# A change to a kernel

A Trainium2 kernel in raw Bass. Each change is traced through the code before it is run; then its result is given, and at the end why.

## The inputs

From the reference program:

~~~python
D_MODEL = 1024
BATCH = 1
SEQ = 1024
DEPTH = 2
N_MIXERS = 2
GRID_W = 64
N_MEM = 256
MEM_HEADS = 4
MEM_DH = 64
MEM_W = MEM_HEADS * MEM_DH
NA_HEADS = 12
NA_DH = 64
NA_W = NA_HEADS * NA_DH
WIN_H_MAX = 8
WIN_W = 16
ML_HEADS = 4
ML_DH = 192
ML_W = ML_HEADS * ML_DH
CONV_K = 5
CHUNK = 128
MIX_W = NA_W + MEM_W
N_EXPERTS = 16
N_GROUPS = 4
EXPERTS_PER_GROUP = N_EXPERTS // N_GROUPS
TOP_K = 2
D_EXPERT = 512
MOE_BLOCK = 128
ALPHA = (2 * DEPTH) ** 0.25
BETA = (8 * DEPTH) ** -0.25
LN_EPS = 1e-5
CHUNK_2 = 64
Q_BLOCK = 128
EPS = 1e-6
ROPE_THETA = 10000.0
RET_HEADS = 4
RET_HEAD_DIM = 64
RET_WIDTH = RET_HEADS * RET_HEAD_DIM
MLA_HEADS = 8
MLA_NOPE = 64
MLA_ROPE = 32
MLA_V = 64
MLA_WIDTH = MLA_HEADS * MLA_V
MLA_Q_RANK = 256
MLA_KV_RANK = 128
GLA_HEADS = 4
GLA_DK = 32
GLA_DV = 64
GLA_KWIDTH = GLA_HEADS * GLA_DK
GLA_WIDTH = GLA_HEADS * GLA_DV
GLA_GATE_RANK = 16
GLA_TAU = 16.0
MIX_WIDTH = RET_WIDTH + MLA_WIDTH + GLA_WIDTH
_drawn_inputs = setup_inputs
def setup_inputs(seed=0):
    out = dict(first_inputs(seed))
    for name, value in second_inputs(seed + 1).items():
        if name != "x":
            out[name + "_2"] = value
    return out
def setup_inputs(seed=0):
    import zlib
    import numpy as np
    out = dict(_drawn_inputs(seed))
    spreads = {}
    factors = {'mem_ln_g': 3.775,
     'mem_ln_b': 3.294,
     'na_rpb': 4.027,
     'ml_skip': 4.178,
     'norm_w_2': 6.975,
     'ada_b_2': 2.887,
     'mla_q_norm_2': 8.0,
     'w_uq_2': 2.735,
     'mla_kv_norm_2': 8.0,
     'gla_b_g2_2': 8.0,
     'gla_norm_2': 8.0,
     'final_norm_2': 2.885}
    for name, (base, spread) in spreads.items():
        noise = np.random.default_rng([zlib.crc32(name.encode()), seed]).standard_normal(out[name].shape)
        drawn = base * np.exp(spread * noise) if base else spread * noise
        out[name] = jnp.asarray(drawn.astype(out[name].dtype))
    for name, factor in factors.items():
        out[name] = (out[name] * factor).astype(out[name].dtype)
    return out
~~~

## The kernel

This version passes the check below. Parts that the changes do not touch are left out, as marked.

~~~python
from contextlib import contextmanager
import numpy as np
import concourse.bass as bass
from concourse import mybir
F32 = mybir.dt.float32
F32R = mybir.dt.float32r
I32 = mybir.dt.int32
U32 = mybir.dt.uint32
ALU = mybir.AluOpType
ACT = mybir.ActivationFunctionType
AX = mybir.AxisListType
P = 128
D = 1024
SEQ = 1024
# ... lines 15 to 24 left out
MEM_HEADS = 4
HEAD = 64
MEM_W = MEM_HEADS * HEAD
NA_HEADS = 12
NA_W = NA_HEADS * HEAD
PAIRS = NA_HEADS // 2
GRID_W = 64
ROWS = SEQ // GRID_W
WIN_H = 8
# ... lines 34 to 39 stand in the diff
AT_XT = 32 * KB
AT_WORK = 64 * KB
AT_CONST = 182 * KB
class Core:
    def __init__(self, io, mem):
# ... lines 45 to 47 left out
        self.eng, self.sem, self.n = eng, sem, 0
# ... lines 49 to 55 left out
def stage(nc, *names, until_here=()):
    sems = [nc.alloc_semaphore(f"{n}_{nc.next_id()}") for n in names]
    with nc.Block() as block:
        yield block, dict(zip(names, sems))
    nc.clear_and_free_semaphores(sems + list(until_here))
    nc.all_engine_barrier()
# ... lines 62 to 64 left out
    def at(self, name, offset, shape, dtype=F32):
        self.n += 1
        size = int(np.prod(shape[1:])) * 4
        assert offset + size <= 207 * KB, (name, offset, size)
        return self.nc.alloc_sbuf_tensor_at(f"{name}_{self.n}", list(shape), dtype, offset=BASE + offset)
# ... lines 70 to 95 left out
    half = 32
# ... lines 97 to 111 left out
def copy_out(eng, dst, src, scale=None):
    if eng.engine == mybir.EngineType.Activation:
        return eng.activation(dst, src, ACT.Copy, scale=1.0 if scale is None else scale)
# ... lines 115 to 125 left out
        self.whole, self.low, self.high, self.split = whole, low, high, False
def tiles_of(tile):
    return [tile[:, k, :] for k in range(tile.shape[1])]
def project(nc, core, chunks, slots, x, lows=None, highs=None, beside=None, front=None, ahead=0, modulation=None, prefetched=None):
# ... lines 130 to 135 left out
    with stage(nc, "weights_loaded0", "weights_loaded1", "products_ready", "even_emptied", "odd_emptied",
               "x_high", "x_low", "first_high", "first_low", "w_high", "w_low", *(front.SEMAPHORES if front else ()), *(beside.SEMAPHORES if beside else ()),
               *(modulation.SEMAPHORES if modulation else ())) as (block, s):
        loaded = [s["weights_loaded0"], s["weights_loaded1"]]
# ... lines 140 to 144 left out
        def _(sp):
            for c, (view, _) in enumerate(chunks):
                if c == 0 and prefetched:
                    sp.wait_ge(prefetched, 16)
                    sp.sem_inc(loaded[0], 16)
                elif c < ahead:
                    sp.sem_inc(loaded[c % 2], 16)
                else:
                    if c >= 2:
                        sp.wait_ge(s["products_ready"], int(ends[c - 2]))
                    elif c == 1 and front:
                        sp.wait_ge(loaded[0], 16)
                    sp.dma_start(slot(c), view).then_inc(loaded[c % 2], 16)
                if beside and c == 1:
                    beside.load(sp, s)
                if modulation:
                    modulation.load(sp, s, c)
                if beside:
                    beside.store(sp, s, emptied, c)
            if modulation:
                modulation.store(sp, s)
            if beside:
                beside.stored(sp, s)
# ... lines 168 to 237 left out
        def empty(eng, parity, lo=0, hi=len(jobs)):
# ... lines 239 to 303 left out
        def _(act):
            if front:
                front.modulate(act, s)
            if split_x:
                for high, whole in zip(x.high, x.whole):
                    act.activation(high, whole, ACT.Copy).then_inc(s["x_high"], 1)
            if modulation:
                modulation.activate(act, s)
            empty(act, 1)
        if beside and beside.USES_POOL:
            @block.gpsimd
            def _(pool):
                beside.pool(pool, s)
# ... lines 317 to 319 left out
    core.const_table = core.mem.at("consts", AT_CONST, [P, CONST_COLS])
    core.const_end = AT_CONST + (CONST_COLS * 4 + 63) // 64 * 64
    at = 0
    core.c = {}
    for name, v in CONSTS.items():
        core.c[name] = core.const_table[:, at:at + v.shape[1]]
# ... lines 326 to 341 left out
def opening(nc, core, x, first_views, slots, lows, highs):
# ... lines 343 to 346 left out
    rows = m.at("mem_rows", W + 64 * KB, [P, T, D])
# ... lines 348 to 350 left out
    bias = m.at("mem_bias", W + 80 * KB + 64, [P, KT])
# ... lines 352 to 368 left out
    def pieces(n):
        t, k0 = group(n)
# ... lines 371 to 376 left out
    with stage(nc, "ident_loaded", "consts_loaded", "rows_loaded", "gains_loaded", "positions_loaded", "zeroed", "zero_stored", "rpb_stored",
# ... lines 378 to 381 left out
        def _(sp):
# ... lines 383 to 393 left out
            flat = core.rpb_pad.rearrange("h r c -> (h r) c")
# ... lines 395 to 400 left out
            first = GRID_W - WIN_W
# ... lines 402 to 406 left out
        def _(pe):
            pe.wait_ge(s["ident_loaded"], 16)
            for n in range(X_GROUPS):
                t, k0 = group(n)
# ... lines 411 to 418 left out
            for n in range(MEM_GROUPS):
                t, k0 = group(n)
# ... lines 421 to 436 left out
        def _(act):
# ... lines 438 to 443 left out
            for n in range(X_GROUPS):
                t, k0 = group(n)
# ... lines 446 to 451 left out
            for n in range(MEM_GROUPS):
                t, k0 = group(n)
                act.wait_ge(s["mem_turned"], n + 1)
                for k in range(k0, k0 + G):
                    ins = act.activation(rowsT[:, k, t * P:(t + 1) * P], core.bank[n][:, (k - k0) * P:(k - k0 + 1) * P], ACT.Identity,
                                         scale=gain[:, k:k + 1], bias=bias[:, k:k + 1])
# ... lines 458 to 465 left out
        def _(dve):
            step = Steps(dve, s["steps"])
            dve.memset(zero[0:90, :], 0.0).then_inc(s["zeroed"], 1)
# ... lines 469 to 476 left out
            for n in range(X_GROUPS):
                t, k0 = group(n)
# ... lines 479 to 512 left out
        for half in range(SEQ // BANK):
            jobs.append((
                lambda w, x, n=n, half=half: [(w[:, k, c0 + n * width:c0 + (n + 1) * width],
                                               x[k][:, half * BANK:(half + 1) * BANK]) for k in range(KT)],
                (width, BANK), lambda e, ps, n=n, half=half: out(e, ps, n, half)))
    return jobs
# ... lines 519 to 524 stand in the diff
    def __init__(self, core, last_job):
        self.core, self.first_job, self.last_job = core, 0, last_job
        m = core.mem
        self.turned = m.at("rpb_turned", AT_X + 20 * KB, [P, RPB_H, GRID_W])
        self.made = [m.at(f"bias_made{i}", AT_X + 20 * KB + 3840 * (i + 1), [P, RPB_H, GRID_W]) for i in range(2)]
    def load(self, sp, s):
        pass
    def store(self, sp, s, emptied, c):
        pad, span = self.core.rpb_pad, 2 * GRID_W
        if c < PAIRS:
            if c >= 1:
                sp.wait_ge(s["bias_negated"], c)
            for side in range(2):
                src = bass.AP(tensor=pad.tensor, offset=pad.offset + (2 * c + side) * RPB_H * span, ap=[[1, GRID_W], [span, RPB_H], [1, GRID_W]])
# ... lines 539 to 556 stand in the diff
    def pool(self, pool, s):
        for pair in range(PAIRS):
            made = self.made[pair % 2]
            pool.wait_ge(s["bias_negated"], pair + 1)
            for side in range(2):
                left = made[side * GRID_W:(side + 1) * GRID_W, :, 0:GRID_W - WIN_W]
                pool.affine_select(out=left, in_=left, compare_op=ALU.is_ge, fill=BIG, base=WIN_W // 2,
                                   pattern=[[0, RPB_H], [1, GRID_W - WIN_W]], channel_multiplier=-1).then_inc(s["bias_masked"], 1)
            pool.wait_ge(s["bias_masked"], 4 * pair + 2)
            for side in range(2):
                right = made[side * GRID_W:(side + 1) * GRID_W, :, WIN_W:GRID_W]
                pool.affine_select(out=right, in_=right, compare_op=ALU.is_ge, fill=BIG, base=WIN_W // 2 - 1 - WIN_W,
                                   pattern=[[0, RPB_H], [-1, GRID_W - WIN_W]], channel_multiplier=1).then_inc(s["bias_masked"], 1)
NA_GROUPS = ((0, 1, 2, 3), (4, 6, 8, 10), (5, 7, 9, 11), (12, 13, 14, 15))
def neighbourhood(nc, core, qT, kT, v, v_odd, bias, mixT):
    m = core.mem
    units = [(r, pair) for pair in range(PAIRS) for rows in NA_GROUPS for r in rows]
# ... lines 574 to 609 stand in the diff
                sp.dma_start(core.router_b[:, :], broadcast_rows(core.io["router_b"])).then_inc(s["router_loaded"], 16)
# ... lines 611 to 619 stand in the diff
        def _(pe):
            def scores(u):
                if u >= 4:
# ... lines 623 to 641 stand in the diff
                step = (window(rows[-1]) - w0) // (PER - 1) // 2
                if part == 0:
                    pe.wait_ge(s["turned_copied"], PER * (g + 1))
                    if g >= 2:
                        pe.wait_ge(s["rows_copied"], g - 1)
                    if w0 == 1 and pair == 0:
                        pe.wait_ge(s["v_shifted"], 32)
                table = v if w0 % 2 == 0 else v_odd
                CH = KEYS // P
                chunks = list(range(CH + step * (PER - 1)))
                chunks.remove(CH - 1)
                chunks.insert(0, CH - 1)
# ... lines 654 to 675 stand in the diff
                if 2 <= i < U + 2:
                    turn(i - 2)
# ... lines 678 to 729 stand in the diff
    NP = 3
    W = MEM_HEADS * N_MEM
    probs = m.at("ma_probs", base, [P, NP, W])
    probsT = m.at("ma_probsT", base + 12 * KB, [P, 2, W])
    low = m.at("ma_low", core.const_end + 1 * KB, [P, U, MEM_HEADS])
    sums = m.at("ma_sums", core.const_end + 1 * KB + 128, [P, U, MEM_HEADS])
    inv = m.at("ma_inv", core.const_end + 1 * KB + 256, [P, U, MEM_HEADS])
    outs = m.at("ma_outs", core.const_end + 4 * KB, [P, 2, MEM_W])
    s_bank = [core.bank[0:2], core.bank[2:4]]
    t_bank, o_bank = core.bank[4:6], core.bank[6:8]
    CH = N_MEM // P
    with stage(nc, "scores_ready", "lows_ready", "exps_ready", "inverted", "turned", "turned_copied", "values_ready", "out_copied", "out_scaled",
               "out_weights", "early_high", "early_low") as (block, s):
        @block.sync
        def _(sp):
            for dst, view in weights.loads[0]:
                sp.dma_start(dst, view).then_inc(s["out_weights"], 16)
            sp.wait_ge(s["out_weights"], 16 * len(weights.loads[0]))
        @block.tensor
        def _(pe):
            def scores(u):
                if u >= 2:
                    pe.wait_ge(s["exps_ready"], u - 1)
                for h in range(MEM_HEADS):
                    p0 = (h % 2) * HEAD
# ... lines 755 to 757 left out
                mm.then_inc(s["scores_ready"], 1)
            def turn(u):
                pe.wait_ge(s["exps_ready"], u + 1)
                for c in range(MEM_HEADS * CH):
                    if u >= 1 and c % 4 == 0:
                        pe.wait_ge(s["turned_copied"], 2 * (u - 1) + c // 4 + 1)
# ... lines 764 to 766 left out
            def values(u):
                pe.wait_ge(s["turned_copied"], 2 * (u + 1))
# ... lines 769 to 777 left out
                pe.wait_ge(s["inverted"], u + 1)
# ... lines 779 to 783 left out
                mm.then_inc(s["values_ready"], 1)
# ... lines 785 to 792 left out
        def _(dve):
            for i in range(U + 4):
                if i < U:
                    dve.wait_ge(s["scores_ready"], i + 1)
                    for n in range(2):
                        ins = dve.tensor_reduce(low[:, i, n:MEM_HEADS:2], s_bank[i % 2][n][:, :].rearrange("p (h k) -> p h k", h=2), AX.X, ALU.min)
                    ins.then_inc(s["lows_ready"], 1)
                if 1 <= i < U + 1:
                    u = i - 1
                    dve.wait_ge(s["exps_ready"], u + 1)
                    dve.reciprocal(inv[:, u, :], sums[:, u, :]).then_inc(s["inverted"], 1)
                if i >= 4:
                    u = i - 4
                    dve.wait_ge(s["values_ready"], u + 1)
                    dve.tensor_copy(outs[:, u % 2, :], o_bank[u % 2][:, 0:MEM_W]).then_inc(s["out_copied"], 1)
                    dve.wait_ge(s["out_copied"], u + 1)
                    dve.tensor_tensor(outT[:, :, u * P:(u + 1) * P], outs[:, u % 2, :].rearrange("p (c q) -> p c q", q=P),
                                      o_bank[u % 2][:, MEM_W:2 * MEM_W].rearrange("p (c q) -> p c q", q=P), ALU.mult).then_inc(s["out_scaled"], 1)
        @block.scalar
        def _(act):
            for i in range(U + 2):
                if i >= 2:
                    u = i - 2
                    if u >= 2:
                        act.wait_ge(s["values_ready"], u - 1)
                    for n in range(2):
                        act.wait_ge(s["turned"], 2 * u + n + 1)
                        act.activation(probsT[:, u % 2, n * BANK:(n + 1) * BANK], t_bank[n][:, :], ACT.Copy).then_inc(s["turned_copied"], 1)
                if i < U:
                    act.wait_ge(s["lows_ready"], i + 1)
                    if i >= NP:
                        act.wait_ge(s["turned"], 2 * (i - NP + 1))
# ... lines 825 to 828 left out
                    ins.then_inc(s["exps_ready"], 1)
        @block.gpsimd
        def _(pool):
            for k in range(len(early.whole)):
                take_high(pool, early.high[k], early.whole[k]).then_inc(s["early_high"], 1)
                pool.wait_ge(s["early_high"], k + 1)
                leave_low(pool, early.low[k], early.whole[k], early.high[k]).then_inc(s["early_low"], 1)
# ... lines 836 to 840 left out
def na_layer(nc, core):
    m = core.mem
    qm = m.at("na_qm", AT_X + 23 * KB, [P, 2, SEQ])
    qT = m.at("na_qT", AT_WORK + 32 * KB, [P, PAIRS, SEQ])
    kT = m.at("na_kT", AT_WORK + 56 * KB, [P, PAIRS, SEQ])
    v = m.at("na_v", AT_WORK + 80 * KB, [P, TILES, NA_W])
    high_a = m.at("na_x_high", AT_X, [P, 5, SEQ], F32R)
    low = m.at("na_x_low", AT_XT, [P, KT, SEQ], F32R)
    high_b = m.at("na_x_high", AT_WORK + 104 * KB, [P, 3, SEQ], F32R)
    w = rows_of(core.io["na_w_in"][0])
    scale = -(HEAD ** -0.5)
# ... lines 852 to 861 left out
    chunks = [(views[c], feature_jobs(0, 2, P, qk_out(c))) for c in range(6)]
    chunks += [(views[6 + c], token_jobs(0, cols, v_out(c))) for c in range(3)]
    chunks.append((views[9], feature_jobs(0, 2, P, lambda e, ps, n, half: copy_out(e, qm[:, n, half * BANK:(half + 1) * BANK], ps, scale))))
    slots, lows, highs = ring(core, cols)
    x = Halves(None, tiles_of(low), tiles_of(high_a) + tiles_of(high_b))
# ... lines 867 to 874 stand in the diff
    mix = Halves(tiles_of(mixT), tiles_of(m.at("mix_low", AT_XT, [P, KT, SEQ], F32R)), tiles_of(m.at("mix_high", AT_WORK, [P, KT, SEQ], F32R)))
    early = Halves(mix.whole[0:PAIRS], mix.low[0:PAIRS], mix.high[0:PAIRS])
    loads, raws, lows, highs = [], [], [], []
    for half in range(2):
        raw = m.at("w_out", AT_WORK + (32 + 16 * half) * KB, [P, KT, BANK])
# ... lines 880 to 884 left out
    memory_attention(nc, core, qm, mixT[:, PAIRS:KT, :], AT_WORK + 96 * KB, weights, early)
    return mix, weights
def const_table():
    return np.concatenate([CONSTS[k] for k in CONSTS], axis=1)
def make_core(nc, io):
    core = Core(io, Memory(nc))
# ... lines 891 to 897 stand in the diff
    core.gate_rows = nc.dram_tensor("gate_rows", (P, 6, SEQ), F32, kind="Internal").ap()
    place_constants(core)
    core.mem_kT = core.mem.at("mem_kT", core.const_end, [P, 2, N_MEM])
    core.mem_v = core.mem.at("mem_v", core.const_end + 2 * KB, [P, N_MEM // P, MEM_W])
    core.const_end += 4 * KB
    core.router_w = core.mem.at("router_w", core.const_end + 9 * KB, [P, KT, 32])
    core.router_b = core.mem.at("router_b", core.const_end + 10 * KB, [P, N_EXPERTS])
    core.cos = core.mem.at("cos", core.const_end + 2 * KB, [P, TILES, 32])
    core.sin = core.mem.at("sin", core.const_end + 3 * KB, [P, TILES, 32])
    core.rstd = core.mem.at("rstd", core.const_end + 768, [P, TILES])
# ... lines 908 to 914 left out
class Modulation:
# ... lines 916 to 918 left out
    SLOTS = 3
    SUMS = 2
# ... lines 921 to 925 left out
        self.core, self.l, self.pace = core, l, pace
# ... lines 927 to 932 left out
        self.shift, self.scale = self.cols[:, 0:KT], self.cols[:, KT:2 * KT]
        self.gate = m.at("gate", core.const_end + 4 * KB, [P, D])
        self.slots = [m.at(f"ada{i}", slots_at + 8 * i * KB, [P, KT, self.WIDTH]) for i in range(self.SLOTS)]
        self.sums = m.at("ada_sums", sums_at, [P, self.SUMS, self.WIDTH])
# ... lines 937 to 939 left out
    def load(self, sp, s, c):
# ... lines 941 to 947 left out
        first = self.SLOTS + self.pace * (c - 2)
# ... lines 949 to 988 left out
    def add_up(self, pe, s, n):
        for c in self.due.get(n - 2, ()):
            sums, ones = self.sums[:, c % self.SUMS, :], self.core.c["ones"]
# ... lines 992 to 1000 left out
        step = Steps(dve, s["mod_steps"])
# ... lines 1002 to 1004 left out
        step.settle(dve.scalar_tensor_tensor(out=self.scale, in0=self.scale, scalar=1.0, in1=self.w_col[:, :], op0=ALU.add, op1=ALU.mult))
# ... lines 1006 to 1008 left out
def residual_norm(nc, core, x, xT, gain, bias, mix, weights, ln_at, source, spill):
# ... lines 1010 to 1019 left out
    with stage(nc, "vectors_loaded", "weights_loaded", *[f"x_loaded{t}" for t in range(TILES)], "mem_high", "mem_low", "w_high", "w_low", "products_ready",
# ... lines 1021 to 1023 left out
        def _(sp):
            for t in range(TILES):
                sp.dma_start(x[:, t, :], source[t * P:(t + 1) * P, :]).then_inc(s[f"x_loaded{t}"], 16)
            for dst, view in weights.loads[1]:
                sp.dma_start(dst, view).then_inc(s["weights_loaded"], 16)
            sp.dma_start(g_rows[:, :], broadcast_rows(gain)).then_inc(s["vectors_loaded"], 16)
            sp.dma_start(b_rows[:, :], broadcast_rows(bias)).then_inc(s["vectors_loaded"], 16)
            for t in range(TILES):
                sp.wait_ge(s["rows_done"], t + 1)
                sp.dma_start(spill[t * P:(t + 1) * P, :], x[:, t, :]).then_inc(s["rows_stored"], 16)
            sp.wait_ge(s["rows_stored"], 16 * TILES)
        @block.tensor
        def _(pe):
# ... lines 1037 to 1058 left out
            for n in range(2 * TILES):
                t, k0 = n // 2, (n % 2) * 4
# ... lines 1061 to 1072 left out
            inverted = Steps(dve, s["inverted"])
# ... lines 1074 to 1118 left out
        def _(act):
            for half in range(2):
                if half:
                    act.wait_ge(s["weights_loaded"], 16 * len(weights.loads[1]))
                    if weights.shared_high:
                        act.wait_ge(s["products_ready"], TILES)
                for k in range(K):
                    if half == 0 and k >= OWN:
                        act.activation(mix.high[k], mix.whole[k], ACT.Copy).then_inc(s["mem_high"], 1)
                    act.activation(weights.highs[half][k], weights.raws[half][k], ACT.Copy).then_inc(s["w_high"], 1)
            for t in range(TILES):
                act.wait_ge(s["variance_ready"], t + 1)
                act.activation(rstd[:, t:t + 1], mv[:, t, 1:2], ACT.Sqrt, bias=core.c["eps_ln"]).then_inc(s["deviation_ready"], 1)
            for n in range(1, 2 * TILES, 2):
                act.wait_ge(s["turned"], n + 1)
                act.activation(xT[:, 4:8, (n // 2) * P:(n // 2 + 1) * P],
                               core.bank[n % BANKS][:, :].rearrange("p (k q) -> p k q", k=4), ACT.Copy).then_inc(s["odd_emptied"], 1)
class EarlyRows:
    TILES = TILES // 2
    def __init__(self, nc, core, layer, x):
        m = core.mem
        self.x, self.source = x, core.token_rows
        self.gain, self.bias = core.io["ln_g"][layer, 1], core.io["ln_b"][layer, 1]
        self.g_rows = m.at("ln_gain", AT_WORK + 16 * KB, [P, D])
        self.b_rows = m.at("ln_bias", AT_WORK + 20 * KB, [P, D])
        self.x_loaded = [nc.alloc_semaphore(f"early_x_loaded{t}_{layer}") for t in range(self.TILES)]
        self.vectors_loaded = nc.alloc_semaphore(f"early_vectors_loaded_{layer}")
# ... lines 1146 to 1156 left out
    def __init__(self, core, x, xT, picks, w, early, source, spill, following=None):
        m = core.mem
        top = core.const_end
        self.core, self.x, self.xT, self.picks, self.w, self.early = core, x, xT, picks, w, early
# ... lines 1161 to 1186 left out
        core, x, xT, diag, bufs, LAG = self.core, self.x, self.xT, self.diag, self.picks.bufs, self.LAG
# ... lines 1188 to 1218 left out
        core, x, xT, off, rstd, rms, LAG = self.core, self.x, self.xT, self.off, self.rstd, self.core.rstd, self.LAG
# ... lines 1220 to 1247 left out
        core, x, xT, w, LAG = self.core, self.x, self.xT, self.w, self.LAG
# ... lines 1249 to 1293 left out
def moe(nc, core, layer, x, xT, turned, following=None):
# ... lines 1295 to 1302 left out
    loaded = [[nc.alloc_semaphore(f"{part}_loaded{i}_{layer}") for part in ("gate", "up", "down")] for i in range(2)]
# ... lines 1304 to 1309 left out
class Picks:
    def __init__(self, nc, core, layer, bufs, slots):
        self.core, self.bufs, self.slots = core, bufs, slots
        self.gathered = [nc.alloc_semaphore(f"picks_gathered{t}_{layer}") for t in range(TILES)]
# ... lines 1314 to 1318 left out
def route(nc, core, x, xT, slots, wts, ids, bounds, parts, loaded):
    m = core.mem
    TE = TILES * N_EXPERTS
# ... lines 1322 to 1330 left out
    biased = tmp([P, TE])
# ... lines 1332 to 1362 left out
        def _(sp):
            load_expert(sp, parts, 0, loaded)
# ... lines 1365 to 1392 left out
        def _(act):
            act.activation(total[:, 0:1], core.c["ones"][:, 0:1], ACT.Sigmoid).then_inc(s["table_ready"], 1)
            for half in range(2):
                act.wait_ge(s["logits_ready"], half + 1)
                act.activation(partial[:, half * BANK:(half + 1) * BANK], b[3 + half][:, :], ACT.Copy).then_inc(s["logits_copied"], 1)
            act.wait_ge(s["logits_summed"], 1)
            act.activation(scores[:, :], b[0][:, 0:TE], ACT.Sigmoid).then_inc(s["scores_ready"], 1)
            act.wait_ge(s["ids_spread"], 1)
            act.activation(found[:, :], b[5][:, 0:P], ACT.Copy).then_inc(s["ids_copied"], 1)
# ... lines 1402 to 1466 left out
def run_experts(nc, core, ids, bounds, parts, loaded, early, norm):
# ... lines 1468 to 1471 left out
    low = [[m.at(f"low_{kind}{i}", AT_WORK + (48 * i + 16 * j) * KB, [P, n_k, n], F32R) for j, (kind, n_k, n) in enumerate(kinds)]
           for i in range(2)]
# ... lines 1474 to 1480 left out
    PIECES = len(slices) // 3
# ... lines 1482 to 1492 left out
    rows = m.at("e_rows", o, [P, D])
# ... lines 1494 to 1512 left out
        def _(sp):
            for e in range(1, N_EXPERTS):
                if e == 1:
                    sp.wait_ge(s["rows_gathered"], 16)
                else:
                    sp.wait_ge(s["out_ready"], end_of(sp, e - 2) * 2 + 2)
                load_expert(sp, parts, e, loaded)
            sp.wait_ge(s["out_ready"], end_of(sp, N_EXPERTS - 2) * 2 + 2)
            early.load(sp)
            norm.sync(sp, s)
# ... lines 1523 to 1693 left out
ML_DH = 192
ML_W = ML_HEADS * ML_DH
HF = ML_DH // 2
# ... lines 1697 to 1700 left out
IEXP, CEXP, WEXP, FLOOR = range(4)
# ... lines 1702 to 1721 left out
        for parity, rows in ((0, slice(P // 2, P)), (1, slice(0, P // 2))):
# ... lines 1723 to 1749 left out
    chunks = [(w[:, :, lo:hi], js) for (lo, hi), js in zip(ml_columns(core), jobs)]
    project(nc, core, chunks, slots, x_parts, lows, highs, beside=Conv(core, xmT, xcT, z_tiles), modulation=core.modulations[1], prefetched=prefetched)
# ... lines 1752 to 1754 left out
    table = gates_and_values(nc, core, gatesT, wq, xmT, vals)
# ... lines 1756 to 1762 left out
    for half, at in enumerate((W, W + 96 * KB)):
# ... lines 1764 to 1778 left out
        self.core, self.xmT, self.xcT, self.z_tiles = core, xmT, xcT, z_tiles
        self.first_job = 18
        self.taps = core.mem.at("conv_w", core.const_end, [P, ML_TILES, CONV_K])
        self.bias = core.mem.at("conv_b", core.const_end + 256, [P, ML_TILES])
# ... lines 1783 to 1785 left out
        with sp.bass.allow_non_contiguous_dma(reason="a few weights a partition"):
# ... lines 1787 to 1835 left out
def gates_and_values(nc, core, gatesT, wq, xmT, vals):
    m = core.mem
    o = AT_X + 24 * KB + 512
    def tile(name, cols, rows=P):
# ... lines 1840 to 1843 left out
    S = STREAMS
    H = S // 2
# ... lines 1846 to 1861 left out
    E = tile("exps", 4 * S)
# ... lines 1863 to 1867 left out
        at = stream(direction, chunk, 0)
# ... lines 1869 to 1874 left out
        def _(sp):
            sp.dma_start(gb[:, :], broadcast_rows(core.io["ml_gate_b"][0].rearrange("g h -> (g h)"))).then_inc(s["loaded"], 16)
            wq.load(sp, s["weights_loaded"])
# ... lines 1878 to 1910 left out
        def _(act):
            act.wait_ge(s["abs_ready"], 1)
            act.activation(ab[:, :], ab[:, :], ACT.Exp, scale=-1.0).then_inc(s["exps"], 1)
            act.wait_ge(s["exps"], 1)
            act.activation(ab[:, :], ab[:, :], ACT.Ln, bias=c["ones"][:, 0:1]).then_inc(s["log_ready"], 1)
            for n, (h, t) in enumerate(pieces):
                act.wait_ge(s["values_ready"], n + 1)
                act.activation(vals[:, t, h, 0:ML_DH], bank[5 + n % v_banks][:, 0:ML_DH], ACT.Copy).then_inc(s["values_copied"], 1)
            act.wait_ge(s["exponents_ready"], 1)
            act.activation(E[:, :], E[:, :], ACT.Exp).then_inc(s["exps_ready"], 1)
# ... lines 1921 to 1950 left out
            dve.tensor_scalar(diag[:, :], c["ident"][0:S, 0:S], peak[:, 0:1], None, ALU.mult).then_inc(s["diag_ready"], 1)
# ... lines 1952 to 1975 left out
        def _(pool):
            wq.clear(pool, s["weights_cleared"])
# ... lines 1978 to 1981 left out
        qk, keys, spread, raw = [[(kind, i) for i in range(n)] for kind, n in self.per_head.items()]
# ... lines 1983 to 1990 left out
    def at(self, kind, i):
        return self.order.index((kind, i))
# ... lines 1993 to 1996 left out
        H0, at = divmod(n, len(self.order))
        kind0, i0 = self.order[at]
        return kind0, self.count(kind0, H0, i0)
def heads(nc, core, xcT, wq, vals, table, hs):
    m = core.mem
    W = AT_WORK
    U = DIRS * TILES
    V = U - DIRS
    DV = ML_DH + 2
    qT = [m.at("ml_qT", W + at * KB, [HF, 2, SEQ]) for at in (32, 96)]
    kT = m.at("ml_kT", W + 40 * KB, [HF, 2, SEQ])
    keys = [m.at("ml_k", at, [P, TILES, ML_DH]) for at in (AT_XT + 25 * KB, W + 112 * KB)]
# ... lines 2009 to 2042 left out
        a, n, half = j // 4, j // 2 % 2, j % 2
# ... lines 2044 to 2054 left out
        def _(sp):
            with nc.allow_non_contiguous_dma(reason="a few weights a partition"):
                sp.dma_start(gain[:, :], columns_of(core.io["ml_norm_g"][0])).then_inc(s["vectors_loaded"], 16)
                sp.dma_start(skip[:, :], columns_of(core.io["ml_skip"][0])).then_inc(s["vectors_loaded"], 16)
            sp.wait_ge(s["keys_ready"], 4 * ML_HEADS)
            sp.dma_start(zT[:, 0:EARLY_TILES, :], core.gate_rows[:, 0:EARLY_TILES, :]).then_inc(s["z_loaded"], 16)
            sp.wait_ge(s["z_loaded"], 16)
            sp.wait_ge(s["intra_ready"], U * LAST)
            sp.dma_start(zT[:, EARLY_TILES:, :], core.gate_rows[:, EARLY_TILES:, :]).then_inc(s["z_loaded"], 16)
            sp.wait_ge(s["z_loaded"], 32)
            sp.wait_ge(s["vectors_loaded"], 32)
# ... lines 2066 to 2231 left out
                dve.tensor_tensor(decay[H % 2][:, d, :, :], decay[H % 2][:, d, :, :], raw[:, :, :], ALU.mult).then_inc(s["probs_ready"], 1)
# ... lines 2233 to 2354 left out
        half = key[1].start // BANK
# ... lines 2356 to 2361 left out
        self.core, self.rows, self.mod = core, rows, mod
        self.whole = m.at("s_xT", AT_XT, [P, 2, KT, BANK])
        self.low = m.at("s_x_low", AT_XT, [P, 2, KT, BANK], F32R)
# ... lines 2365 to 2386 left out
        half, k = divmod(n, KT)
# ... lines 2388 to 2422 left out
    for dst, a, b in ((tmp[0], x1, cos), (tmp[1], x2, sin), (tmp[2], x2, cos), (tmp[3], x1, sin)):
# ... lines 2424 to 2438 left out
        self.core, self.l, self.qk, self.gate, self.gla, self.gqk = core, l, qk, gate, gla, gqk
# ... lines 2440 to 2444 left out
        self.probs = m.at("ret_probs", W + 30 * KB, [P, 2, 2 * P])
# ... lines 2446 to 2470 left out
        with sp.bass.allow_non_contiguous_dma(reason="a few weights a partition"):
# ... lines 2472 to 2493 left out
        for pair in range(2):
# ... lines 2495 to 2516 left out
        for side in range(2):
# ... lines 2518 to 2536 left out
                mm = pe.transpose(tile(t)[0:GATE_RANK, :], self.gla[:, t, 0:GATE_RANK], c["ident"])
# ... lines 2538 to 2558 left out
                mm = pe.transpose(tile(t), self.gqk[:, 1, t * P:(t + 1) * P], c["ident"])
# ... lines 2560 to 2566 left out
        core, state, c = self.core, self.state, self.core.c
# ... lines 2568 to 2627 left out
        for half in range(2):
# ... lines 2629 to 2703 left out
    c, psum, LATENT, GLA = core.c, core.psum, core.bank[0:4], core.bank[4:8]
# ... lines 2705 to 2731 left out
        at = (n % 8) // 2 * HEAD
# ... lines 2733 to 2739 left out
        def _(sp):
            weights.load(sp, s["uq_loaded"], s["kv_loaded"])
# ... lines 2742 to 2970 left out
        self.Qn, self.Qr, self.ident = Qn, Qr, core.c["ident"]
# ... lines 2972 to 2998 left out
        self.keys = list(self.number)
# ... lines 3000 to 3026 left out
    U = PAIRS_ * TILES
    qnT = [first.qnT, m.at("mla_qnT", W + 70 * KB, [P, SEQ])]
    qrT = [first.qrT, m.at("mla_qrT", X + 26 * KB, [P, SEQ])]
    probs = [[m.at("mla_probs", at, [P, SEQ]) for at in pair] for pair in
             ((W + 62 * KB, W + 66 * KB), (W + 109 * KB, W + 113 * KB), (core.const_end - 4 * KB, core.const_end + 4 * KB))]
# ... lines 3032 to 3250 left out
        def _(act):
            for n in range(U + G.LAG):
                p, i = divmod(n, TILES)
                if n >= G.LAG:
                    copy_turned(act, n - G.LAG, 1, slice(0, 1))
                if n < U:
                    for side in range(2):
                        if i < 4:
                            act.wait_ge(s["reduced"], 2 * pieces_before(n) + side + 1)
                        elif side == 0:
                            act.wait_ge(s["lows_ready"], combined_before(n) + 1)
                        row = probs[n % NP][side][:, 0:(i + 1) * P]
                        act.activation(row, row, ACT.Exp, bias=low[:, n, side:side + 1], scale=-1.0,
                                       accum_out=sums[:, p, i // 4, side, i % 4:i % 4 + 1]).then_inc(s["probs_ready"], 1)
                if n >= G.LAG:
                    copy_turned(act, n - G.LAG, 1, slice(1, None))
# ... lines 3267 to 3534 left out
~~~

## The check

Each version is built for the chip and then run in the instruction-level simulator with its race detector on. The run must end, and the outputs must be finite and agree with the reference within bounds. A version can fail by a data race, a semaphore race, a deadlock, NaN or inf, wrong values, a read of memory that it has not written, or a refusal by the build. The simulator fills memory that was never written with NaN and refuses most reads of bytes that still belong to an earlier tile.

## Change 1, to the kernel above

~~~diff
--- before.py
+++ after.py
@@ -34,6 +34,9 @@
 WIN_W = 16
 RPB_H = 2 * WIN_H - 1
 RPB_W = 2 * WIN_W - 1
+HALF_W = GRID_W // 2
+NEAR_W = HALF_W + WIN_W // 2
+FAR = GRID_W - NEAR_W
 KB = 1024
 BASE = 16512
 AT_X = 0
@@ -519,6 +522,14 @@
 def token_jobs(c0, cols, out):
     return [(lambda w, x, t=t: [(x[k][:, t * P:(t + 1) * P], w[:, k, c0:c0 + cols]) for k in range(KT)],
              (P, cols), lambda e, ps, t=t: out(e, ps, t)) for t in range(TILES)]
+def load_bias(sp, core, pair, tables, loaded):
+    for swapped in range(2):
+        for half in range(2):
+            for side in range(2):
+                to = half * HEAD + (side ^ swapped) * HALF_W
+                q0 = side * GRID_W + half * HALF_W
+                sp.dma_start(tables[swapped][to:to + HALF_W, :, :].rearrange("p r c -> p (r c)"),
+                             core.bias_rows[pair, q0:q0 + HALF_W, :]).then_inc(loaded, 16)
 class BiasTable:
     USES_POOL, USES_TENSOR = True, False
     SEMAPHORES = ("bias_turned", "bias_negated", "bias_masked", "bias_stored")
@@ -539,18 +550,23 @@
                 sp.dma_start(self.turned[side * GRID_W:(side + 1) * GRID_W, :, :], src).then_inc(s["bias_turned"], 16)
         if 2 <= c < PAIRS + 2:
             sp.wait_ge(s["bias_masked"], 4 * (c - 1))
-            sp.dma_start(self.core.bias_rows[c - 2], self.made[c % 2][:, :, :].rearrange("p r c -> p (r c)")).then_inc(s["bias_stored"], 16)
+            rows = self.core.bias_rows[c - 2].rearrange("p (r c) -> p r c", c=NEAR_W)
+            for side in range(2):
+                for half in range(2):
+                    q = slice(side * GRID_W + half * HALF_W, side * GRID_W + (half + 1) * HALF_W)
+                    sp.dma_start(rows[q, :, :], self.made[c % 2][q, :, half * FAR:half * FAR + NEAR_W]).then_inc(s["bias_stored"], 16)
     def stored(self, sp, s):
-        sp.wait_ge(s["bias_stored"], 16 * PAIRS)
+        sp.wait_ge(s["bias_stored"], 64 * PAIRS)
+        load_bias(sp, self.core, 0, self.core.first_bias, self.core.first_bias_loaded)
     def before(self, eng, s, n):
         if n >= self.last_job:
-            eng.wait_ge(s["bias_stored"], 16 * PAIRS)
+            eng.wait_ge(s["bias_stored"], 64 * PAIRS)
     def vector(self, dve, s, n):
         pair = n // 2
         if n % 2 and pair < PAIRS:
             dve.wait_ge(s["bias_turned"], 32 * (pair + 1))
             if pair >= 2:
-                dve.wait_ge(s["bias_stored"], 16 * (pair - 1))
+                dve.wait_ge(s["bias_stored"], 64 * (pair - 1))
             dve.tensor_scalar(self.made[pair % 2][:, :, :], self.turned[:, :, ::-1], -1.0, None, ALU.mult).then_inc(s["bias_negated"], 1)
     def scalar(self, act, s, n):
         pass
@@ -574,36 +590,36 @@
     U = len(units)
     PER = 4
     KEYS = WIN_H * GRID_W
+    NEAR = WIN_H * NEAR_W
     NP = 4
     base = AT_WORK + 104 * KB
-    probs = [m.at("na_probs", at, [P, KEYS]) for at in (base, base + 2 * KB, base + 4 * KB, AT_WORK + 30 * KB)]
+    probs = [m.at("na_probs", at, [P, KEYS + FAR]) for at in (AT_XT + 24 * KB, AT_XT + 27 * KB, base, base + 3 * KB)]
+    grid = [tile[:, 0:KEYS].rearrange("p (r c) -> p r c", c=GRID_W) for tile in probs]
+    near = [tile[:, :, FAR:GRID_W] for tile in grid]
     probsT = [m.at("na_probsT", AT_WORK + 21 * KB, [P, PER, KEYS]), m.at("na_probsT", base + 6 * KB, [P, PER, KEYS])]
     low = m.at("na_low", AT_WORK + 29 * KB, [P, U])
     sums = m.at("na_sums", AT_WORK + 29 * KB + 384, [P, U])
     s_bank, t_bank, o_bank = (core.bank[0:4], core.bank[4:6], core.bank[6:8])
+    t_banks = core.psum[:, 4:6, :]
     GROUPS = len(NA_GROUPS)
-    NB = 3
+    NB = len(bias)
     def window(r):
         return min(max(r - WIN_H // 2, 0), ROWS - WIN_H)
+    def tables(pair):
+        return bias[(pair - 1) % NB] if pair else core.first_bias
     zero = m.at("zero_row", AT_X + 31 * KB, [P, 256])
     pieces = core.expert_rows.rearrange("(b p) (c n) -> p b c n", p=P, n=256)
-    with stage(nc, *[f"bias_loaded{pair}" for pair in range(PAIRS)], "zeroed", "router_cleared", "router_loaded", "rows_zeroed", "v_shifted", "scores_ready", "biased", "exps_ready",
-               "probs_ready", "turned", "turned_copied", "values_ready", "inverted", "rows_copied") as (block, s):
+    with stage(nc, *[f"bias_loaded{pair}" for pair in range(1, PAIRS)], "zeroed", "sides_zeroed", "router_cleared", "router_loaded", "rows_zeroed", "v_shifted",
+               "scores_ready", "biased", "exps_ready", "probs_ready", "turned", "turned_copied", "values_ready", "inverted", "rows_copied",
+               until_here=[core.first_bias_loaded]) as (block, s):
+        def bias_loaded(pair):
+            return s[f"bias_loaded{pair}"] if pair else core.first_bias_loaded
         @block.sync
         def _(sp):
-            def load_bias(pair):
-                loaded = s[f"bias_loaded{pair}"]
-                for swapped in range(2):
-                    table = bias[:, pair % NB, swapped, :, :].rearrange("p r c -> p (r c)")
-                    for side in range(2):
-                        from_side = side ^ swapped
-                        sp.dma_start(table[side * HEAD:(side + 1) * HEAD, :],
-                                     core.bias_rows[pair, from_side * HEAD:(from_side + 1) * HEAD, :]).then_inc(loaded, 16)
-            load_bias(0)
             sp.dma_start(v_odd[0:64, 0:7, :], v[64:128, 0:7, :]).then_inc(s["v_shifted"], 16)
             sp.dma_start(v_odd[64:128, 0:7, :], v[0:64, 1:8, :]).then_inc(s["v_shifted"], 16)
-            for pair in range(1, NB):
-                load_bias(pair)
+            for pair in range(1, NB + 1):
+                load_bias(sp, core, pair, tables(pair), bias_loaded(pair))
             sp.wait_ge(s["router_cleared"], 1)
             with sp.bass.allow_non_contiguous_dma(reason="16 columns a row"):
                 sp.dma_start(core.router_w[:, :, 0:N_EXPERTS], rows_of(core.io["router_w"])).then_inc(s["router_loaded"], 16)
@@ -611,9 +627,9 @@
             sp.wait_ge(s["zeroed"], 1)
             for b in range(pieces.shape[1]):
                 sp.dma_start(pieces[:, b], zero[:, :].unsqueeze(1).to_broadcast([P, D // 256, 256])).then_inc(s["rows_zeroed"], 16)
-            for pair in range(NB, PAIRS):
+            for pair in range(NB + 1, PAIRS):
                 sp.wait_ge(s["biased"], ROWS * (pair - NB + 1))
-                load_bias(pair)
+                load_bias(sp, core, pair, tables(pair), bias_loaded(pair))
             sp.wait_ge(s["router_loaded"], 32)
             sp.wait_ge(s["rows_zeroed"], 16 * pieces.shape[1])
         @block.tensor
@@ -623,19 +639,27 @@
                     pe.wait_ge(s["biased"], u - 2)
                 for swapped in range(2):
                     r, pair = units[u + swapped]
-                    k0 = window(r) * GRID_W
-                    for side in range(2):
-                        p0, to = side * HEAD, (side ^ swapped) * HEAD
-                        mm = pe.matmul(s_bank[(u + swapped) % 4][to:to + HEAD, :], qT[p0:p0 + HEAD, pair, r * GRID_W:(r + 1) * GRID_W],
-                                       kT[p0:p0 + HEAD, pair, k0:k0 + KEYS], start=True, stop=True)
+                    row0 = window(r)
+                    for half in range(2):
+                        q0 = r * GRID_W + half * HALF_W
+                        for side in range(2):
+                            p0, to = side * HEAD, half * HEAD + (side ^ swapped) * HALF_W
+                            keys = kT[p0:p0 + HEAD, pair, row0 * GRID_W:row0 * GRID_W + KEYS].rearrange("p (r c) -> p r c", c=GRID_W)
+                            mm = pe.matmul(s_bank[(u + swapped) % 4][to:to + HALF_W, 0:NEAR], qT[p0:p0 + HEAD, pair, q0:q0 + HALF_W],
+                                           keys[:, :, half * FAR:half * FAR + NEAR_W], start=True, stop=True)
                 mm.then_inc(s["scores_ready"], 1)
             def turn(u):
                 pe.wait_ge(s["probs_ready"], u + 1)
-                if u >= 2:
-                    pe.wait_ge(s["turned_copied"], u - 1)
-                for c in range(KEYS // P):
-                    mm = pe.transpose(t_bank[u % 2][:, c * P:(c + 1) * P], probs[u % NP][:, c * P:(c + 1) * P], core.c["ident"])
-                mm.then_inc(s["turned"], 1)
+                if u % 2 == 0 and u:
+                    pe.wait_ge(s["turned_copied"], u)
+                for c in range(WIN_H // 2):
+                    at = (u % 2) * (KEYS // 2) + c * HEAD
+                    for half in range(2):
+                        rows, first = slice(half * HEAD, (half + 1) * HEAD), c * P + (0 if half else FAR)
+                        mm = pe.transpose(t_bank[half][:, at:at + HEAD], probs[u % NP][rows, first:first + P],
+                                          core.c["ident"][rows, rows])
+                if u % 2:
+                    mm.then_inc(s["turned"], 2)
             def values(g, part):
                 pair, rows = g // GROUPS, NA_GROUPS[g % GROUPS]
                 w0 = window(rows[0])
@@ -654,22 +678,25 @@
                 half = (len(chunks) + 1) // 2
                 for n, c in list(enumerate(chunks))[part * half:(part + 1) * half]:
                     using = [a for a in range(PER) if 0 <= c - step * a < CH]
-                    a0, count = using[0], len(using)
-                    for side in range(2):
-                        h = 2 * pair + side
-                        first = (c - step * a0) * P + side * HEAD
-                        if count > 1:
-                            stride = KEYS - step * P
+                    runs = [using] if len(using) % 2 == 0 or len(using) == 1 else [using[:1], using[1:]] if using[0] % 2 else [using[:-1], using[-1:]]
+                    for run in runs:
+                        a0, count = run[0], len(run)
+                        for side in range(2):
+                            h = 2 * pair + side
+                            at = a0 * KEYS + (c - step * a0) * P + (side ^ (a0 % 2)) * HEAD
                             flat = probsT[g % 2][:, :, :].rearrange("p a n -> p (a n)")
-                            at = a0 * KEYS + first
-                            moving = bass.AP(tensor=flat.tensor, offset=flat.offset + at, ap=[list(flat.ap[0]), [stride, count], [1, HEAD]])
-                        else:
-                            moving = probsT[g % 2][:, a0, first:first + HEAD]
-                        mm = pe.matmul(o_bank[g % 2][side * HEAD:(side + 1) * HEAD, a0 * HEAD:(a0 + count) * HEAD],
-                                       table[:, w0 // 2 + c, h * HEAD:(h + 1) * HEAD], moving,
-                                       start=(n == 0), stop=(n == len(chunks) - 1))
+                            if count > 1:
+                                stride = KEYS - step * P
+                                moving = bass.AP(tensor=flat.tensor, offset=flat.offset + at, ap=[list(flat.ap[0]), [2 * stride, count // 2],
+                                                 [stride + (1 - 2 * side) * HEAD, 2], [1, HEAD]])
+                            else:
+                                moving = flat[:, at:at + HEAD]
+                            mm = pe.matmul(o_bank[g % 2][side * HEAD:(side + 1) * HEAD, a0 * HEAD:(a0 + count) * HEAD],
+                                           table[:, w0 // 2 + c, h * HEAD:(h + 1) * HEAD], moving,
+                                           start=(n == 0), stop=(n == len(chunks) - 1))
                 if part == 1:
                     mm.then_inc(s["values_ready"], 1)
+            pe.wait_ge(s["sides_zeroed"], 2 * NP)
             for i in range(-2, U + 6, 2):
                 if i + 2 < U:
                     scores(i + 2)
@@ -678,52 +705,57 @@
                     turn(i - 1)
                 if i >= 6:
                     values((i - 6) // PER, (i - 6) % PER // 2)
+        @block.gpsimd
+        def _(pool):
+            for n in range(NP):
+                pool.memset(grid[n][:, :, 0:FAR], 0.0).then_inc(s["sides_zeroed"], 1)
+                pool.memset(probs[n][:, KEYS:KEYS + FAR], 0.0).then_inc(s["sides_zeroed"], 1)
         @block.vector
         def _(dve):
             dve.memset(zero[:, :], 0.0).then_inc(s["zeroed"], 1)
             dve.memset(core.router_w[:, :, :], 0.0).then_inc(s["router_cleared"], 1)
-            for i in range(U + 1):
+            for i in range(U + 8):
                 if i < U:
                     r, pair = units[i]
                     d0 = window(r) - r + WIN_H - 1
                     dve.wait_ge(s["scores_ready"], i // 2 + 1)
                     if i % ROWS == 0:
-                        dve.wait_ge(s[f"bias_loaded{pair}"], 64)
+                        dve.wait_ge(bias_loaded(pair), 128)
                     if i >= NP:
-                        dve.wait_ge(s["turned"], i - NP + 1)
-                    dve.tensor_tensor_reduce(probs[i % NP][:, :], s_bank[i % 4][:, :],
-                                             bias[:, pair % NB, i % 2, d0:d0 + WIN_H, :].rearrange("p r c -> p (r c)"),
+                        dve.wait_ge(s["turned"], (i - NP) // 2 * 2 + 2)
+                    dve.tensor_tensor_reduce(near[i % NP], s_bank[i % 4][:, 0:NEAR].rearrange("p (r c) -> p r c", c=NEAR_W),
+                                             tables(pair)[i % 2][:, d0:d0 + WIN_H, :],
                                              1.0, 3.0e38, ALU.add, ALU.min, low[:, i:i + 1]).then_inc(s["biased"], 1)
-                if i >= 1:
+                if 1 <= i <= U:
                     u = i - 1
                     dve.wait_ge(s["exps_ready"], u + 1)
                     dve.reciprocal(sums[:, u:u + 1], sums[:, u:u + 1]).then_inc(s["inverted"], 1)
                     dve.wait_ge(s["inverted"], u + 1)
-                    dve.tensor_scalar(probs[u % NP][:, :], probs[u % NP][:, :], sums[:, u:u + 1], None, ALU.mult).then_inc(s["probs_ready"], 1)
+                    dve.tensor_scalar(near[u % NP], near[u % NP], sums[:, u:u + 1], None, ALU.mult).then_inc(s["probs_ready"], 1)
+                if i >= 11 and (i - 11) % PER == 0:
+                    g = (i - 11) // PER
+                    pair, rows = g // GROUPS, NA_GROUPS[g % GROUPS]
+                    every = rows[1] - rows[0]
+                    dve.wait_ge(s["values_ready"], g + 1)
+                    q0 = rows[0] * GRID_W
+                    dst = mixT[:, pair, q0:q0 + PER * every * GRID_W].rearrange("p (a e q) -> p a e q", a=PER, e=every)[:, :, 0, :]
+                    dve.tensor_copy(dst, o_bank[g % 2][:, 0:PER * GRID_W].rearrange("p (a q) -> p a q", a=PER)).then_inc(s["rows_copied"], 1)
         @block.scalar
         def _(act):
-            for i in range(U + 6):
+            for i in range(U + 2):
                 if i < U:
                     act.wait_ge(s["biased"], i + 1)
-                    act.activation(probs[i % NP][:, :], probs[i % NP][:, :], ACT.Exp, bias=low[:, i:i + 1], scale=-1.0,
+                    act.activation(near[i % NP], near[i % NP], ACT.Exp, bias=low[:, i:i + 1], scale=-1.0,
                                    accum_out=sums[:, i:i + 1]).then_inc(s["exps_ready"], 1)
-                if 2 <= i < U + 2:
-                    u = i - 2
+                if i >= 3 and i % 2:
+                    u = i - 3
                     g = u // PER
-                    act.wait_ge(s["turned"], u + 1)
+                    act.wait_ge(s["turned"], i - 1)
                     if g >= 2:
                         act.wait_ge(s["values_ready"], g - 1)
-                    turned = t_bank[u % 2][:, :].rearrange("p (c s q) -> p c s q", s=2, q=HEAD)
-                    act.activation(probsT[g % 2][:, u % PER, :].rearrange("p (c s q) -> p c s q", s=2, q=HEAD),
-                                   turned if u % 2 == 0 else turned[:, :, ::-1, :], ACT.Copy).then_inc(s["turned_copied"], 1)
-                if i >= 6 and (i - 6) % PER == PER - 1:
-                    g = (i - 6) // PER
-                    pair, rows = g // GROUPS, NA_GROUPS[g % GROUPS]
-                    every = rows[1] - rows[0]
-                    act.wait_ge(s["values_ready"], g + 1)
-                    q0 = rows[0] * GRID_W
-                    dst = mixT[:, pair, q0:q0 + PER * every * GRID_W].rearrange("p (a e q) -> p a e q", a=PER, e=every)[:, :, 0, :]
-                    act.activation(dst, o_bank[g % 2][:, 0:PER * GRID_W].rearrange("p (a q) -> p a q", a=PER), ACT.Copy).then_inc(s["rows_copied"], 1)
+                    dst = probsT[g % 2][:, u % PER:u % PER + 2, :].rearrange("p a n -> p (a n)")
+                    act.activation(dst.rearrange("p (k h q) -> p h k q", h=2, q=HALF_W), t_banks.rearrange("p h (k q) -> p h k q", q=HALF_W),
+                                   ACT.Copy).then_inc(s["turned_copied"], 2)
 def memory_attention(nc, core, qT, outT, base, weights, early):
     m = core.mem
     U = TILES
@@ -867,8 +899,10 @@
     x.high_a, x.high_b, x.low_all, x.split = high_a, high_b, low, True
     opening(nc, core, x, views[0:2], slots, lows, highs)
     before_last = sum(len(jobs) for _, jobs in chunks[:-1])
+    core.first_bias = [m.at("na_first_bias", at, [P, RPB_H, NEAR_W]) for at in (AT_X + 20 * KB, core.const_end + 4 * KB)]
+    core.first_bias_loaded = nc.alloc_semaphore("first_bias_loaded")
     project(nc, core, chunks, slots, x, lows, highs, beside=BiasTable(core, before_last), ahead=2, modulation=core.modulations[0])
-    bias = m.at("na_bias", AT_X, [P, 3, 2, RPB_H, GRID_W])
+    bias = [[m.at("na_bias", AT_X + (2 * n + swapped) * RPB_H * NEAR_W * 4, [P, RPB_H, NEAR_W]) for swapped in range(2)] for n in range(4)]
     mixT = m.at("mixT", AT_XT, [P, KT, SEQ])
     v_odd = m.at("na_v_odd", AT_WORK, [P, 7, NA_W])
     neighbourhood(nc, core, qT, kT, v, v_odd, bias, mixT)
@@ -891,7 +925,7 @@
     core.psum = nc.alloc_psum_tensor("psum", [P, BANKS, BANK], F32)
     core.bank = [core.psum[:, i, :] for i in range(BANKS)]
     core.rpb_pad = nc.dram_tensor("rpb_pad", (NA_HEADS, RPB_H, 2 * GRID_W), F32, kind="Internal").ap()
-    core.bias_rows = nc.dram_tensor("bias_rows", (PAIRS, P, RPB_H * GRID_W), F32, kind="Internal").ap()
+    core.bias_rows = nc.dram_tensor("bias_rows", (PAIRS, P, RPB_H * NEAR_W), F32, kind="Internal").ap()
     core.mod_gates = nc.dram_tensor("mod_gates", (DEPTH, D), F32, kind="Internal").ap()
     core.token_rows = nc.dram_tensor("token_rows", (SEQ, D), F32, kind="Internal").ap()
     core.expert_rows = nc.dram_tensor("expert_rows", (33 * P, D), F32, kind="Internal").ap()
~~~

### Trace

1. The hunks, in order.
 - Constants: HALF_W = 32, NEAR_W = 32 + 8 = 40, FAR = 24.
 - `load_bias`: 8 DMAs fill two [P, 15, 40] tables.
 - `BiasTable`: four stores per pair, `bias_stored` counted by 64, and a new load of pair 0 in `stored`.
 - `neighbourhood` setup: `probs` moved and widened to 536 columns, views `grid` and `near`, `t_banks` over banks 4 and 5, `NB` = 4, semaphore `sides_zeroed`, `first_bias_loaded` cleared with the stage.
 - `scores`: 32-row outputs, 320 columns. `turn`: half-height transposes, one bank per half.
 - `values`: runs of even length or of one. Pool: new memsets.
 - DVE: narrow reads, plus the row copy moved from ACT. ACT: one copy per two units.
 - `na_layer` and `make_core`: the new tables and the narrower DRAM rows.

2. Does a 40-column slice keep every allowed key? The left mask keeps c >= q - 8 and applies to c < 48. The right mask keeps c <= q + 7 and applies to c >= 16. For q = 0..31 the largest key is max(15, 38) = 38, inside 0..39. For q = 32..63 the smallest is min(48, q - 8), at least 24, inside 24..63. The dropped columns all held BIG, so their exponentials were zero.

3. Bias stores. `made[c % 2][q, :, half * FAR:half * FAR + NEAR_W]` gives [32, 15, 40] against `rows[q, :, :]` of the same shape. Four DMAs give 64 a pair and 384 in all, as `stored` and `before` wait. Could a later pair's stores fill DVE's `64 * (pair - 1)`? For pair 2 (wait 64), pair 1's stores come at c = 3, after `sp.wait_ge(s["bias_negated"], 3)`, which is itself after that DVE wait. For pair 5 (wait 256), pair 4's stores at c = 6 have no such wait. SP has there waited for `products_ready` at `ends[4]`, 20 jobs, while DVE's step for pair 5 sits at n = 11. The lines tying these are left out. Issue order is otherwise unchanged.

4. `load_bias(... first_bias ...)` in `stored`. `first_bias[0]` occupies bytes 20480..22880 of AT_X, over `turned`. The last read of `turned` is the negation of pair 5, then `bias_negated`, Pool's `bias_masked`, SP's store and the 384 wait. That chain closes it. `qm` starts at 23 KB, beyond it. `first_bias[1]` is at const_end + 4 KB, 2400 bytes. `router_w` is at +9 KB and `cos`/`sin` end at +4 KB. `gate` shares that place, but its load is not printed, and `ma_outs` already uses that place later in the same layer. Where `modulations[0]` puts `sums_at` is not printed either.

5. The `first_bias_loaded` count: 8 × 16 = 128, the value DVE waits for. It is not in `project`'s clear list, and `until_here` clears it after the DVE wait. Pairs 1..4 go to `bias[0..3]`, 8 × 2400 = 19200 bytes, below 20 KB. Pair 5 reuses `bias[0]`, which pair 1 read, after `biased` reaches 16 × (5 - 4 + 1) = 32, the end of pair 1.

6. The moved `probs`. AT_XT + 24 KB and + 27 KB lie in mixT chunks 6 and 7. This stage writes only chunks 0..5, and `memory_attention` takes `mixT[:, PAIRS:KT, :]` in a later stage. Each tile is 2144 bytes, so base, base + 3 KB and base + 6 KB do not meet.

7. Scores. `to = half * HEAD + (side ^ swapped) * HALF_W` takes 0, 32, 64, 96, each once per bank. The Trainium skill (the PSUM page) measures errors for row tiles meeting in one bank × quadrant; here the two row tiles always write different quadrants, and each `start` clears only its own. 320 columns fit a bank. Table rows in `load_bias` use the same `to`, and `i % 2` equals `swapped`.

8. The shifted layout. Are all transposed bytes written and in the right key order? `near` is columns 24..63 of each 64. For half 1, `first` = 128c, and keys 24..63 sit at their own columns, with zeros at 0..23. For half 0, `first` = 128c + 24: columns 24..63 are keys 0..39 and 64..87 are zeros for keys 40..63. The same follows for the second row. For c = 3 the slice ends at 536, whose last 24 are `probs[n][:, KEYS:KEYS + FAR]`. Pool writes both zero parts, 8 increments, and PE starts with `sides_zeroed` >= 8. No later writer touches them.

9. Transposes. A [64, 128] input and a 64 × 64 identity block on the same partitions give [128, 64]. The two row tiles write different banks, 4 and 5. Columns `(u % 2) * 256 + c * 64` fill 512 for two units. `mm.then_inc(s["turned"], 2)` raises a question, since the skill's overview says compute semaphores step by 1. The Bass pages word it as "can increment by 1", which does not forbid 2. It remains a small risk.

10. ACT copy. Source [P, 2, 16, 32], destination "(k h q) -> p h k q" with k = 16. Each 128-column chunk becomes slot 0's 64 queries, then slot 1's, slot being side ^ swapped. The PSUM input spans two banks in one read, which the skill's advanced-details page allows on TRN2. All 1024 destination columns are written.

11. Values. A run of more than one must start at an even a0. Step 0 groups use [0..3] always. Step 1 groups give c = 1: [0,1]; c = 2: [0,1],[2]; c = 3: [0..3]; c = 4: [1],[2,3]; c = 5: [2,3]; c = 0 and 6: singles. Every longer run starts even. From an even a0, side 0 goes offset 0 then +64, and side 1 goes 64 then -64, as the steps state. The first chunk, c = 3, has one run over all 256 columns, so `start` clears nothing live.

12. Waiting order, first trips. PE i = 2 needs `biased` 2 and `probs_ready` 2; DVE gives the second at i = 2, needing no `turned`. `turned` is 2. DVE i = 4 and 5 need 2. ACT i = 3 does its exponential, then copies at `turned` 2, giving `turned_copied` 2 for turn(2). DVE i = 6 needs 4, from `probs_ready` 4 at DVE i = 4. Values(0,1) come at PE i = 8, needing `probs_ready` 8 from DVE i = 8; DVE's row copy waits at i = 11.

13. Middle and last trips. ACT i = 11 needs `values_ready` 1, from PE i = 8. Values(2,0) at PE i = 14 needs `rows_copied` 1, from DVE i = 11. Last: ACT i = 97 copies units 94 and 95 at `turned` 96; PE i = 100 ends group 23; DVE's last copy is i = 103, within range(104). No cycle appears.

14. Reuse. DVE overwrites `probs` for unit i after `turned` covers unit i - 4. PE overwrites banks 4 and 5 after `turned_copied` u. Group g's `probsT` is rewritten after `values_ready` g - 1, and its o_bank after `rows_copied` g - 1. The strided reduce and `accum_out` cover three-dimensional operands; both accumulate one value per partition.

15. Weighing. No certain fault is met. The riskiest new access is the transpose reading the zero columns and the 24-column tail, closed by `pe.wait_ge(s["sides_zeroed"], 2 * NP)`. Remaining doubt lies in the increment of 2, the unprinted user of const_end + 4 KB, and the pair 5 store count. The forecast is that the version passes.

Verdict before the run: it passes the check (chance of passing: 80 in 100).

### Result

The version passed the check. It also gave the right result on a Trainium2 chip.

## Why change 1 passed

A near version deadlocked:

~~~text
DeadlockException: Deadlock detected!
simulate(): machine quiescent with 6 timeline(s) still parked — deadlock:
  The program has branches, so an instruction said to be still to come may never run.
  Core 0: DVE is stuck at I-5133 (TensorCopy, kernel.py:742): values_ready_2605 (Sem119) is 24 and must be >= 25. Everything found on this core that adds to it has run; PE I-4395 (Matmult, kernel.py:694) is the last in program order.
[cut]
~~~

From that version to this one:

~~~diff
--- before.py
+++ after.py
@@ -715,5 +715,5 @@
             dve.memset(zero[:, :], 0.0).then_inc(s["zeroed"], 1)
             dve.memset(core.router_w[:, :, :], 0.0).then_inc(s["router_cleared"], 1)
-            for i in range(U + 12):
+            for i in range(U + 8):
                 if i < U:
                     r, pair = units[i]
~~~

The easiest break is the row copy that moved from the scalar engine to the vector engine. `if i >= 11 and (i - 11) % PER == 0:` carries no upper test of its own, so `for i in range(U + 8):` alone sets how many groups are copied.

`units` holds 6 pairs × 16 rows, so U = 96 and there are 24 groups, 0 to 23. The vector loop ends at i = 103, where (103 - 11) // 4 = 23, and `dve.wait_ge(s["values_ready"], g + 1)` asks for 24. The tensor loop's last values call is at i = 100, group 23, part 1, and its increment makes 24. The counts agree.

In the near version `range(U + 12)` runs to i = 107. There (107 - 11) // 4 = 24, so the same wait asks for 25. The message says this: DVE is stuck at the TensorCopy, `values_ready` "is 24 and must be >= 25", and everything found that adds to it has run. The differing line is that bound, and the rule, that a wait needs as many increments as it asks for, comes from the code and the message. The other limits are explicit: `if i < U` for scores and `if 1 <= i <= U` for normalising.

This version passed the check and gave the right result on a chip.

The trace in hindsight. Step 13 decided the point that the near version breaks: group 23 ends at PE i = 100, and the last copy is i = 103 in `range(104)`, which recounts exactly. It did not ask what one more trip would demand, and step 15 ranked the zero columns as riskier; no run shows a version without them. Steps 3 and 4 rested partly on left-out lines (the order before pair 5, the load of `gate`, where `modulations[0]` puts `sums_at`). The result settles that the build accepts the increment of 2 and that the check found no race in those places; the chip run shows right values, not that every order is safe.

To carry over. When a copy moves to another engine's loop and its guard has only a lower limit, work out the last trip that passes the guard and compare the count it waits for with the total increments the producer makes.
